# A change to a kernel

A Trainium2 kernel in Tile. Each change is traced through the code before it is run; then its result is given, and at the end why.

## The inputs

From the reference program:

~~~python
D_MODEL = 1024
BATCH = 1
SEQ = 1024
DEPTH = 2
DEC_BATCH = 8
DEC_SEQ = 1
PAST_LEN = 1024
PAGE_SIZE = 128
DIFF_HEADS = 4
DIFF_DK = D_MODEL // 16
DIFF_DV = 2 * DIFF_DK
GLA_HEADS = 4
GLA_DV = (D_MODEL - DIFF_HEADS * DIFF_DV) // GLA_HEADS
GLA_DK = GLA_DV // 2
GLA_GATE_RANK = 16
GLA_GATE_NORM = 16.0
GLA_CHUNK = 64
Q_BLOCK = 128
ROPE_THETA = 10000.0
D_FF = -(-8 * D_MODEL // (3 * 256)) * 256
EPS = 1e-6
COL_SIZES = (DIFF_HEADS * 2 * DIFF_DK, DIFF_HEADS * 2 * DIFF_DK, DIFF_HEADS * DIFF_DV,
             GLA_HEADS * GLA_DK, GLA_HEADS * GLA_DK, GLA_HEADS * GLA_DV, GLA_HEADS * GLA_DV,
             GLA_GATE_RANK)
D_IN = sum(COL_SIZES)
MIX_WIDTH = DIFF_HEADS * DIFF_DV + GLA_HEADS * GLA_DV
kernel_name = 'hybrid_diffattn_gla_decode_step'
_drawn_inputs = setup_inputs
def setup_inputs(seed: int = 0) -> dict:
    key = jax.random.key(seed)
    ks = jax.random.split(key, 20)
    n_pages = PAST_LEN // PAGE_SIZE
    n_used = DEC_BATCH * n_pages
    n_phys = n_used + max(1, n_used // 4)
    page_table = jax.random.permutation(ks[0], n_phys)[:n_used].reshape(DEC_BATCH, n_pages).astype(jnp.int32)
    f32 = jnp.float32
    nrm = lambda k, s: jax.random.normal(k, s, f32)
    gain = lambda k, s: 1.0 + 0.02 * nrm(k, s)
    return {
        'x_prompt': nrm(ks[1], (BATCH, SEQ, D_MODEL)),
        'x_sample': nrm(ks[2], (DEC_BATCH, DEC_SEQ, D_MODEL)),
        'cache_k': nrm(ks[3], (DEPTH, n_phys, PAGE_SIZE, DIFF_HEADS, 2, DIFF_DK)),
        'cache_v': nrm(ks[4], (DEPTH, n_phys, PAGE_SIZE, DIFF_HEADS, DIFF_DV)),
        'state_gla': nrm(ks[5], (DEPTH, DEC_BATCH, GLA_HEADS, GLA_DK, GLA_DV)),
        'page_table': page_table,
        'norm1': gain(ks[6], (DEPTH, D_MODEL)),
        'w_in': nrm(ks[7], (DEPTH, D_MODEL, D_IN)) * D_MODEL ** -0.5,
        'q_norm': gain(ks[8], (DEPTH, DIFF_DK)),
        'k_norm': gain(ks[9], (DEPTH, DIFF_DK)),
        'lambda_qk': 0.1 * nrm(ks[10], (DEPTH, 4, DIFF_DK)),
        'subln': gain(ks[11], (DEPTH, DIFF_DV)),
        'w_a2': nrm(ks[12], (DEPTH, GLA_GATE_RANK, GLA_HEADS * GLA_DK)) * GLA_GATE_RANK ** -0.5,
        'b_a': 0.1 * nrm(ks[13], (DEPTH, GLA_HEADS * GLA_DK)),
        'gla_norm': gain(ks[14], (DEPTH, GLA_DV)),
        'w_out': nrm(ks[15], (DEPTH, MIX_WIDTH, D_MODEL)) * MIX_WIDTH ** -0.5,
        'norm2': gain(ks[16], (DEPTH, D_MODEL)),
        'w_gu': nrm(ks[17], (DEPTH, D_MODEL, 2 * D_FF)) * D_MODEL ** -0.5,
        'w_down': nrm(ks[18], (DEPTH, D_FF, D_MODEL)) * D_FF ** -0.5,
    }
def setup_inputs(seed=0):
    import zlib
    import numpy as np
    out = dict(_drawn_inputs(seed))
    spreads = {}
    factors = {'q_norm': 3.765, 'subln': 3.418, 'gla_norm': 5.157, 'norm2': 3.099}
    for name, (base, spread) in spreads.items():
        noise = np.random.default_rng([zlib.crc32(name.encode()), seed]).standard_normal(out[name].shape)
        drawn = base * np.exp(spread * noise) if base else spread * noise
        out[name] = __import__('jax').numpy.asarray(drawn.astype(out[name].dtype))
    for name, factor in factors.items():
        out[name] = (out[name] * factor).astype(out[name].dtype)
    return out
~~~

## The kernel

This version passes the check below. Parts that the changes do not touch are left out, as marked.

~~~python
import math
from contextlib import ExitStack
import numpy as np
import concourse.bass as bass
import concourse.tile as tile
from concourse import mybir
from concourse._compat import with_exitstack
F32 = mybir.dt.float32
F32R = mybir.dt.float32r
BF16 = mybir.dt.bfloat16
I32 = mybir.dt.int32
U8 = mybir.dt.uint8
AF = mybir.ActivationFunctionType
ALU = mybir.AluOpType
AX = mybir.AxisListType
PSUM = bass.MemoryType.PSUM
DRAM = bass.MemoryType.DRAM
P = 128
DM = 1024
KD = DM // P
SEQ = 1024
NT = SEQ // P
NB = 8
TOK = SEQ + NB
CH = TOK // 3
HALF = 512
COLS = (HALF, HALF + NB)
WM = HALF + NB
PIECES = ((0, HALF), (HALF, HALF + WM // 2), (HALF + WM // 2, TOK))
TICK = 20
MIX_START = 24.0
DEPTH = 2
PAST = 1024
NPG = 8
NPHYS = 80
H = 4
DK = 64
DV = 128
RANK = 16
NPB = 5
LAG = 2
GRH = 3
VPOOL = (0, 2, 4, 6)
GSC = 1.0 / 16.0
DFF = 2816
NF = DFF // P
EPS = 1e-6
LEVELS = (64, 32, 16, 8, 4, 2)
C_Q, C_K, C_V = 0, 512, 1024
C_GQ, C_GK, C_GV, C_GG, C_GR = 1536, 1792, 2048, 2560, 3072
BIG = 3.0e38
def f(ap):
    return ap.bitcast(F32)
# ... lines 54 to 61 left out
):
    nc = tc.nc
    PE, ACT, DVE, POOL, SP = nc.tensor, nc.scalar, nc.vector, nc.gpsimd, nc.sync
    w_queues = (ACT, SP, SP)
    const = ctx.enter_context(tc.tile_pool(name="const", bufs=1))
    dram = ctx.enter_context(tc.tile_pool(name="dram", bufs=1, space=DRAM))
    def cst(name, shape, dt=F32):
        return const.tile(shape, dt, name=name, tag=name)
    def mm(out, lhsT, rhs, start, stop):
        PE.matmul(out, lhsT=lhsT, rhs=rhs, start=start, stop=stop, skip_group_check=True)
    def pe_t(out, in_, n):
        PE.matmul(out, lhsT=in_, rhs=ident[:n, :n], is_transpose=True)
    def act(out, in_, func, **kw):
        return ACT.activation(out, in_, func, **kw)
    clock = {"base": 0, "top": 0, "dense": 0.0, "mix": 0.0}
    def span_start():
        clock.update(base=tc.cur_priority + 10, top=0, dense=0.0, mix=0.0)
        marks.clear()
    def at(us):
        clock["top"] = max(clock["top"], tc.cur_priority)
        tc.cur_priority = clock["base"] + int(us * TICK)
    def dense(us):
        at(clock["dense"])
        clock["dense"] += us
    def mix(us):
        at(clock["mix"])
        clock["mix"] += us
    marks = []
    def mark_at(us, ahead=0):
        i = max([0] + [n for n, m in enumerate(marks) if m[0] <= us])
        return marks[max(0, i - ahead)]
    def behind(slot, ahead=0):
        return tc.issue_after(mark_at(clock["mix"], ahead)[slot].ins)
    def span_end():
        at(max(clock["dense"], clock["mix"]))
        tc.cur_priority = max(tc.cur_priority, clock["top"]) + 1
    last_silu = []
    preload = []
    def load_ln_exp():
        with ExitStack() as st:
            if last_silu:
                st.enter_context(tc.issue_after(last_silu[-1].ins))
            preload.append(ACT.preload_act_table_set("natural_log_exp_and_others"))
    def after_preload(ins):
        tc.add_manual_dep(ins.ins, preload[-1].ins.name,
                          mybir.DependencyInfo(mybir.DependencyClass.NoSync, mybir.DependencyReason.DATA), reason="act table")
    def tt(out, a, b, op, eng=None):
        return (eng or DVE).tensor_tensor(out, a, b, op=op)
    def stt(out, in0, scalar, in1, op0, op1, eng=None):
        (eng or DVE).scalar_tensor_tensor(out=out, in0=in0, scalar=scalar, in1=in1, op0=op0, op1=op1)
    def bc(ap, shape):
        return ap.to_broadcast(shape)
    ident = cst("ident", [P, P])
    SP.dma_start(ident, c_ident)
    ones_dm = cst("ones_dm", [P, P])
    DVE.memset(ones_dm, 1.0 / DM)
    ones_dv = cst("ones_dv", [P, P])
    DVE.memset(ones_dv, 1.0 / DV)
    ones_1 = cst("ones_1", [P, 1])
    DVE.memset(ones_1, 1.0)
    eps_t = cst("eps", [P, 1])
    DVE.memset(eps_t, EPS)
    nln64 = cst("nln64", [P, 1])
    DVE.memset(nln64, -math.log(DK))
    xH = cst("xH", [P, KD, TOK], F32R)
    xL = cst("xL", [P, KD, TOK], F32R)
    xs = cst("xs", [P, KD, 40], F32R)
    POOL.memset(f(xs), 0.0)
    ssq = cst("ssq", [P, TOK])
    rstd = cst("rstd", [P, TOK])
    rcol = cst("rcol", [P, NT + 1])
    r2 = cst("r2", [P, NT + 1])
    lnr = cst("lnr", [P, NT + 1])
    lnm = cst("lnm", [P, NT + 1])
    g1c = cst("g1c", [P, DEPTH, KD])
    g2c = cst("g2c", [P, DEPTH, KD])
    SP.dma_start(g1c, norm1.rearrange("l (k p) -> p l k", p=P))
    load_ln_exp()
    pt_sb = cst("pt_sb", [1, NB * NPG], I32)
    sel = cst("sel", [64, 32])
    cm = cst("cm", [64, 2])
    hsel = cst("hsel", [P, 2])
    lvl = cst("lvl", [P, len(LEVELS) + 2, 64], U8)
    subg = cst("subg", [P, DEPTH])
    glag = cst("glag", [P, DEPTH])
    bac = cst("bac", [P, DEPTH, 2])
    nlam = cst("nlam", [P, DEPTH])
    coef = cst("coef", [P, DEPTH, 2])
    dcoef = cst("dcoef", [64, DEPTH])
    lam_init = [0.8 - 0.6 * math.exp(-0.3 * l) for l in range(DEPTH)]
    subg1 = cst("subg1", [P, DEPTH])
    ssqc = cst("ssqc", [P, NT + 1])
    def col_stats(rows, cols, src, scale):
        after_preload(act(lnm[rows, cols], src, AF.Ln, scale=scale, bias=eps_t[rows]))
        act(rcol[rows, cols], lnm[rows, cols], AF.Exp, scale=-0.5)
        act(r2[rows, cols], lnm[rows, cols], AF.Exp, scale=-1.0, bias=nln64[rows])
        act(lnr[rows, cols], lnm[rows, cols], AF.Copy, scale=-0.5)
    def rms_rows(pool, psp, tag, ttag="nrt"):
        for t in range(3):
            sl = slice(t * CH, (t + 1) * CH)
            ps = psp.tile([P, 512], F32, name="nrm", tag=tag)
            mm(ps[:, :CH], ones_dm, ssq[:, sl], True, True)
            tmp = pool.tile([P, CH], F32, name="nrt", tag=ttag, bufs=1)
            after_preload(act(tmp, ps[:, :CH], AF.Ln, bias=eps_t))
            act(rstd[:, sl], tmp, AF.Exp, scale=-0.5)
    def rms_cols(X, psp, tag):
        ps = psp.tile([P, 512], F32, name="nrc", tag=tag)
        for i in range(4 * X, 4 * X + 4):
            mm(ps[:, i:i + 1], ssq[:, i * P:(i + 1) * P], ones_dm[:, 0:1], True, True)
        cols = slice(4 * X, 4 * X + 4)
        col_stats(slice(0, P), cols, ps[:, cols], 1.0)
        if X:
            mm(ps[0:NB, NT:NT + 1], ssq[:, SEQ:TOK], ones_dm[:, 0:1], True, True)
            cols = slice(NT, NT + 1)
            col_stats(slice(0, NB), cols, ps[0:NB, cols], 1.0)
    def prep_cols(wps, l, c0, ns, w, step, q=SP, gr=False, width=None):
        Hs, Ls = [], []
        n = ns * w + (RANK if gr else 0)
        width = width or n
        for k in range(KD):
            raw = wps[0].tile([P, width], F32, name="raw", tag="raw", bufs=4)
            if ns == 1:
                q.dma_start(raw, w_in[l, k * P:(k + 1) * P, c0:c0 + w])
            else:
                b0 = c0 - c0 % step
                q.dma_start(raw[:, :ns * w].rearrange("p (s c) -> p s c", s=ns),
                            w_in[l, k * P:(k + 1) * P, b0:b0 + ns * step]
                            .rearrange("p (s c) -> p s c", s=ns)[:, :, c0 % step:c0 % step + w])
            if gr:
                q.dma_start(raw[:, ns * w:n], w_in[l, k * P:(k + 1) * P, C_GR:C_GR + RANK])
            wh = wps[1].tile([P, width], F32R, name="wh", tag="wh", bufs=9)
            wl = wps[2].tile([P, width], F32R, name="wl", tag="wl", bufs=9)
            g = g1c[:, l, k:k + 1]
            act(wh[:, :n], raw[:, :n], AF.Copy, scale=g)
            stt(wl[:, :n], raw[:, :n], g, f(wh[:, :n]), ALU.mult, ALU.subtract)
            Hs.append(wh)
            Ls.append(wl)
        return Hs, Ls
    def gemm_tok(ps, n, Hs, Ls, i):
        for k in range(KD):
            if i < NT:
                ts = slice(i * P, (i + 1) * P)
                mm(ps[:, :n], xH[:, k, ts], Hs[k][:, :n], k == 0, False)
                mm(ps[:, :n], xL[:, k, ts], Hs[k][:, :n], False, False)
                mm(ps[:, :n], xH[:, k, ts], Ls[k][:, :n], False, k == KD - 1)
            else:
                mm(ps[0:40, :n], xs[:, k, :], Hs[k][:, :n], k == 0, False)
                mm(ps[0:40, :n], xs[:, k, :], Ls[k][:, :n], False, k == KD - 1)
    def gemm_feat(ps, c0, Hs, Ls, t):
        a, b = PIECES[t]
        for k in range(KD):
            mm(ps[:, :b - a], Hs[k][:, c0:c0 + P], xH[:, k, a:b], k == 0, False)
            mm(ps[:, :b - a], Hs[k][:, c0:c0 + P], xL[:, k, a:b], False, False)
            mm(ps[:, :b - a], Ls[k][:, c0:c0 + P], xH[:, k, a:b], False, k == KD - 1)
    scr_q = [dram.tile([NB, H * 2 * DK], F32, name=f"scr_q{l}") for l in range(DEPTH)]
    scr_sn = [dram.tile([NB, 2 * H], F32, name=f"scr_sn{l}") for l in range(DEPTH)]
    scr_gv = [dram.tile([NB, H * DV], F32, name=f"scr_gv{l}") for l in range(DEPTH)]
    scr_v = [dram.tile([NB, H * DV], F32, name=f"scr_v{l}") for l in range(DEPTH)]
    scr_oh = [[dram.tile([H, P, HALF], F32, name=f"scr_oh{l}{x}") for x in range(2)] for l in range(DEPTH)]
    scr_ol = [[dram.tile([H, P, HALF], F32, name=f"scr_ol{l}{x}") for x in range(2)] for l in range(DEPTH)]
    smp = ctx.enter_context(tc.tile_pool(name="smp", bufs=1))
    page_dma = []
    def layer(l):
        sn = smp.tile([NB, 2 * H], F32, name="sn", tag="sn")
        osf = smp.tile([P, 2 * H, NB], F32, name="osf", tag="osf")
        smc = smp.tile([P, 2, 3, NB], F32, name="smc", tag="smc")
        gsm = smp.tile([P, H, NB], F32, name="gsm", tag="gsm")
        if l:
            sample_cols()
        with ExitStack() as octx:
            with ExitStack() as mix_:
                pgp = mix_.enter_context(tc.tile_pool(name="pgp", bufs=1, reuse_waits="tile", side="right"))
                with ExitStack() as dctx:
                    wa2 = phase_d(l, dctx, sn, pgp)
                ogb = octx.enter_context(tc.tile_pool(name="ogb", bufs=1, reuse_waits="tile"))
                og1 = ogb.tile([P, H, WM], F32, name="og1", tag="og1")
                oga = octx.enter_context(ExitStack())
                ogp = oga.enter_context(tc.tile_pool(name="oga", bufs=1, reuse_waits="tile"))
                og0 = ogp.tile([P, H, HALF], F32, name="og0", tag="og0")
                ogs = (og0, og1)
                with ExitStack() as gctx:
                    phase_g(l, gctx, ogs, smc, gsm, wa2)
            with ExitStack() as pctx:
                psD = pctx.enter_context(tc.tile_pool(name="psD", bufs=2, space=PSUM, reuse_waits="tile"))
                psn = pctx.enter_context(tc.tile_pool(name="psn", bufs=2, space=PSUM, reuse_waits="tile"))
                psX = pctx.enter_context(tc.tile_pool(name="psX", bufs=2, space=PSUM, reuse_waits="tile"))
                wps = [pctx.enter_context(tc.tile_pool(name=n, bufs=1, reuse_waits="tile", side="right")) for n in ("wFr", "wFh", "wFl")]
                span_start()
                with ExitStack() as fctx:
                    with ExitStack() as actx:
                        ac = new_acc(actx)
                        cp = actx.enter_context(tc.tile_pool(name="dec", bufs=1, reuse_waits="tile", side="right"))
                        acc = out_half(l, 0, og0, osf, ac, wps, psD)
                        oga.close()
                        ffn_half(l, 0, acc, ac, wps, psD, psn, fctx)
                        clock["mix"] = MIX_START
                        decode(l, cp, osf, smc, gsm, psX)
                    actx = pctx.enter_context(ExitStack())
                    ac = new_acc(actx)
                    acc = out_half(l, 1, og1, osf, ac, wps, psD)
                ffn_half(l, 1, acc, ac, wps, psD, psn, actx)
                span_end()
    def load_page(dst, src, idx):
        with ExitStack() as st:
            if len(page_dma) >= 4:
                st.enter_context(tc.issue_after(page_dma[-4].ins))
            st.enter_context(behind(1))
            r = SP.value_load(pt_sb[0:1, idx:idx + 1], min_val=0, max_val=NPHYS - 1)
            page_dma.append(SP.dma_start(dst, src[bass.ds(r, 1)].rearrange("o p c -> (o p) c")))
    def load_consts(dp):
        def tmp(dt=F32):
            return dp.tile([P, SEQ], dt, name="ctmp", tag="wT", bufs=4)
        SP.dma_start(pt_sb, page_table)
        SP.dma_start(sel, c_sel)
        SP.dma_start(cm, c_cm)
        SP.dma_start(hsel, c_hsel)
        SP.dma_start(g2c, norm2.rearrange("l (k p) -> p l k", p=P))
        SP.dma_start(subg, subln.rearrange("l p -> p l"))
        SP.dma_start(glag, gla_norm.rearrange("l p -> p l"))
        SP.dma_start(bac, b_a.rearrange("l (k p) -> p l k", p=P))
        lq = tmp().rearrange("p (l c) -> p l c", l=DEPTH)[:, :, :4 * DK]
        SP.dma_start(lq, lambda_qk.rearrange("l a d -> (l a d)").unsqueeze(0).to_broadcast([P, DEPTH * 4 * DK]).rearrange("p (l c) -> p l c", l=DEPTH))
        lvi = tmp(I32)[:, :(len(LEVELS) + 2) * 64].rearrange("p (l c) -> p l c", c=64)
        SP.dma_start(lvi, c_lvl)
        DVE.tensor_copy(lvl, lvi)
        pr = tmp()[:, :DEPTH * 2 * DK].rearrange("p (l a d) -> p l a d", l=DEPTH, a=2)
        lv = lq.rearrange("p l (a b d) -> p l a b d", a=2, b=2)
        for l in range(DEPTH):
            tt(pr[:, l], lv[:, l, :, 0, :], lv[:, l, :, 1, :], ALU.mult)
        sm = tmp()[:, :DEPTH * 2].rearrange("p (l a) -> p l a", l=DEPTH)
        DVE.tensor_reduce(out=sm, in_=pr, axis=AX.X, op=ALU.add)
        after_preload(act(sm, sm, AF.Exp))
        for l in range(DEPTH):
            stt(nlam[:, l:l + 1], sm[:, l, 1:2], -lam_init[l], sm[:, l, 0:1], ALU.add, ALU.subtract)
            DVE.memset(coef[:, l, 0:1], 1.0)
            DVE.tensor_copy(coef[:, l, 1:2], nlam[:, l:l + 1])
            stt(dcoef[:, l:l + 1], cm[:, 1:2], nlam[0:64, l:l + 1], cm[:, 0:1], ALU.mult, ALU.add)
            DVE.tensor_scalar(out=subg1[:, l:l + 1], in0=subg[:, l:l + 1], scalar1=1.0 - lam_init[l], scalar2=None, op0=ALU.mult)
    def load_x(dp, psS, tiles):
        for i in tiles:
            n = P if i < NT else NB
            t0 = i * P
            xt = dp.tile([P, DM], F32, name="xt", tag="sc", bufs=4)
            SP.dma_start(xt[:n], x_prompt[t0:t0 + n, :] if i < NT else x_sample)
            for g in range(2):
                ps = psS.tile([P, 4, P], F32, name="ldps", tag="S")
# ... lines 308 to 310 left out
                act(xH[:, 4 * g:4 * g + 4, t0:t0 + n], ps[:, :, :n], AF.Copy)
                tt(xL[:, 4 * g:4 * g + 4, t0:t0 + n], ps[:, :, :n], f(xH[:, 4 * g:4 * g + 4, t0:t0 + n]), ALU.subtract)
            sq = dp.tile([P, 4, 256], F32, name="sq0", tag="wT", bufs=4).rearrange("p a b -> p (a b)")
            if i % 2:
# ... lines 315 to 324 left out
    def row_sums(psS):
        for i in range(NT + 1):
            n = P if i < NT else NB
            ps = psS.tile([P, 4, P], F32, name="ldps", tag="S")
            mm(ps[:, 0, :n], bc(ssqc[:n, i:i + 1], [n, P]), ident[:n, :n], True, True)
            act(ssq[:, i * P:i * P + n], ps[:, 0, :n], AF.Copy, scale=1.0 / P)
    def sample_cols():
        DVE.tensor_copy(xs[:, :, 0:NB], f(xH[:, :, SEQ:TOK]))
        DVE.tensor_copy(xs[:, :, 32:32 + NB], f(xL[:, :, SEQ:TOK]))
    def phase_d(l, dctx, sn, pgp):
        pp, dpa, wr, wh_, wl_, dpb = [dctx.enter_context(tc.tile_pool(name=n, bufs=1, reuse_waits="tile"))
                                      for n in ("dpp", "dpA", "wDr", "wDh", "wDl", "dpB")]
        wp = (wr, wh_, wl_)
        class Two:
            def tile(self, shape, dt, name, tag, bufs=2):
                return (dpa if tag in ("sc", "sqo", "zs", "v", "qhh") else dpb).tile(shape, dt, name=name, tag=tag, bufs=bufs)
        dp = Two()
        cg = pp.tile([P, NT + 1, 2, DK], F32, name="cg", tag="cg", bufs=1)
        sg = pp.tile([P, NT + 1, 2, DK], F32, name="sg", tag="sg", bufs=1)
        psS = dctx.enter_context(tc.tile_pool(name="psS", bufs=3, space=PSUM, reuse_waits="tile"))
        psT = dctx.enter_context(tc.tile_pool(name="psT", bufs=2, space=PSUM, reuse_waits="tile"))
        psg = dctx.enter_context(tc.tile_pool(name="psg", bufs=3, space=PSUM, reuse_waits="tile"))
        if l:
            rms_cols(0, psT, "T")
        def head(h):
# ... lines 350 to 356 left out
            def proj(i):
                n = P if i < NT else NB
                ps = psg.tile([P, 512], F32, name="psq", tag="g")
                gemm_tok(ps, nc_, Hs, Ls, i)
                if i == NT:
                    z = dp.tile([NB, 384 + RANK], F32, name="zs", tag="zs", bufs=1)
                    z2 = dp.tile([P, 512], F32, name="zs2", tag="sqo", bufs=1)[0:NB, :nc_]
# ... lines 364 to 368 left out
                qn = pp.tile([P, 256], F32, name="qn", tag="qn", bufs=2)
                ms = pp.tile([P, 4], F32, name="ms", tag="ms", bufs=2)
# ... lines 371 to 373 left out
                rs = pp.tile([P, 4], F32, name="rs", tag="rs", bufs=2)
                act(rs[:n], ms[:n], AF.Exp, scale=-0.5, bias=lnr[:n, i:i + 1])
                t2 = pp.tile([P, 256], F32, name="t2", tag="t2", bufs=1)
                qk = pp.tile([P, 256], F32, name="qk", tag="t1", bufs=2)
# ... lines 378 to 380 left out
                qs = src[:n, 0:256].rearrange(v22, a=2, m=2)
                tt(qk[:n].rearrange(v22, a=2, m=2), qs, bc(cg[:n, i, :, :].unsqueeze(2), [n, 2, 2, DK]), ALU.mult)
                tt(t2[:n].rearrange(v22, a=2, m=2), qs, bc(sg[:n, i, :, :].unsqueeze(2), [n, 2, 2, DK]), ALU.mult)
                tt(qk[:n].rearrange(vr, a=4, s=2), qk[:n].rearrange(vr, a=4, s=2),
                   t2[:n].rearrange(vr, a=4, s=2)[:, :, ::-1, :], ALU.add)
                tt(qk[:n].rearrange(v4, a=4), qk[:n].rearrange(v4, a=4), bc(rs[:n].unsqueeze(2), [n, 4, DK]), ALU.mult)
                v = dp.tile([P, DV], F32, name="v", tag="v", bufs=10)
                act(v[:n], src[:n, 256:384], AF.Copy, scale=rcol[:n, i:i + 1])
                if has_gr:
                    grt = pp.tile([P, RANK], F32, name="grt", tag="grt", bufs=2)
                    act(grt[:n], src[:n, 384:nc_], AF.Copy, scale=rcol[:n, i:i + 1])
                if i == NT:
                    if has_gr:
                        tp = psT.tile([P, 512], F32, name="tpgr", tag="T")
# ... lines 395 to 406 left out
                tp = psT.tile([P, 512], F32, name="tpqk", tag="T")
# ... lines 408 to 412 left out
                qhh = dp.tile([P, 2, P], F32R, name="qhh", tag="qhh", bufs=LAG + 2)
                ql = qlz[nql[0] % len(qlz)]
                nql[0] += 1
                act(qhh, bc(tp[:, 0:128].unsqueeze(1), [P, 2, P]), AF.Copy)
                for m in range(2):
                    r = slice(64 * m, 64 * m + 64)
                    tt(ql[r, m, :], tp[r, 0:128], f(qhh[r, m, :]), ALU.subtract)
                act(qhh[64:128, 0, :], tp[0:64, 0:128], AF.Copy)
                act(qhh[0:64, 1, :], tp[64:128, 0:128], AF.Copy)
                if i % 4 == 0:
                    kt[i // 4] = dp.tile([P, 2, 512], F32R, name="kt", tag="kt", bufs=3)
                kk = kt[i // 4]
                c = slice((i % 4) * P, (i % 4 + 1) * P)
                act(kk[:, :, c], bc(tp[:, 128:256].unsqueeze(1), [P, 2, P]), AF.Copy)
                tt(kk[64:128, 0, c], tp[0:64, 128:256], f(kk[0:64, 0, c]), ALU.subtract)
                tt(kk[0:64, 1, c], tp[64:128, 128:256], f(kk[64:128, 1, c]), ALU.subtract)
                qts[i] = (qhh, ql)
            wTs = []
            def attend(i):
                qhh, ql = qts.pop(i)
                n = (i + 1) * P
                sms = dp.tile([P, 2], F32, name="sms", tag="sms")
                scs = []
                for m in range(2):
                    sc = dp.tile([P, SEQ], F32, name="sc", tag="sc", bufs=4)
                    mx = dp.tile([P, 2], F32, name="mx", tag="mx", bufs=3)
                    for pi in range(0, n, 512):
                        w = min(512, n - pi)
                        ps = psS.tile([P, 512], F32, name="psS", tag="S")
# ... lines 442 to 452 left out
                rr = dp.tile([P, 2], F32, name="rr", tag="rr")
# ... lines 454 to 456 left out
                act(w_[:, :n], w_[:, :n], AF.Copy, scale=rr[:, 0:1])
                stt(w_[:, :n], scs[1][:, :n], rr[:, 1:2], w_[:, :n], ALU.mult, ALU.add)
                half = i % 2
                if half == 0:
                    wTs.clear()
                    for g in range(0, i + 2, 4):
                        wTs.append(dp.tile([P, 4, 256], F32, name="wT", tag="wT", bufs=4))
                for g in range(0, i + 1, 4):
                    c = min(4, i + 1 - g)
                    tp = psT.tile([P, 4, P], F32, name="tpw", tag="T")
# ... lines 467 to 470 left out
                if half == 1:
                    po = psT.tile([P, 512], F32, name="po", tag="T")
# ... lines 473 to 475 left out
                    if i == 1:
                        oraw.append(dp.tile([P, SEQ], F32, name="oraw", tag="oraw", bufs=1))
                    act(oraw[0][:, (i - 1) * P:(i + 1) * P], po[:, :256], AF.Copy)
            def finish():
                o = oraw[0]
                for t in range(2):
                    ts = slice(t * 512, (t + 1) * 512)
                    sqo = dp.tile([P, 512], F32, name="sqo", tag="sqo", bufs=1)
                    act(sqo, o[:, ts], AF.Square)
                    ps = psS.tile([P, 512], F32, name="psN", tag="S")
                    mm(ps, ones_dv, sqo, True, True)
                    act(sqo, ps, AF.Ln, bias=eps_t)
                    act(sqo, sqo, AF.Exp, scale=-0.5)
                    stt(o[:, ts], o[:, ts], subg1[:, l:l + 1], sqo, ALU.mult, ALU.mult)
                oh = dp.tile([P, SEQ], F32R, name="oh", tag="sc", bufs=4)
                ol = dp.tile([P, SEQ], F32R, name="ol", tag="sc", bufs=4)
                act(oh, o, AF.Copy)
                tt(ol, o, f(oh), ALU.subtract)
                for x in range(2):
                    SP.dma_start(scr_oh[l][x][h], f(oh[:, x * HALF:(x + 1) * HALF]))
# ... lines 496 to 504 left out
        gqk = pp.tile([P, 2, DK], F32, name="gqk", tag="gqk", bufs=1)
        SP.dma_start(gqk[:, 0, :], q_norm[l:l + 1, :].to_broadcast([P, DK]))
        SP.dma_start(gqk[:, 1, :], k_norm[l:l + 1, :].to_broadcast([P, DK]))
        for tab, src, one in ((cg, c_cos, c_cosn), (sg, c_sin, c_sinn)):
            for a in range(2):
                SP.dma_start(tab[:, 0:NT, a, :], src)
                SP.dma_start(tab[0:NB, NT, a, :], one)
                tt(tab[:, 0:NT, a, :], tab[:, 0:NT, a, :], bc(gqk[:, a, :].unsqueeze(1), [P, NT, DK]), ALU.mult, POOL)
                tt(tab[0:NB, NT, a, :], tab[0:NB, NT, a, :], gqk[0:NB, a, :], ALU.mult, POOL)
        mb = dp.tile([P, SEQ], BF16, name="mb", tag="mb", bufs=1)
        POOL.memset(mb, 0.0)
        POOL.affine_select(out=mb[:, SEQ - P:], in_=mb[:, SEQ - P:], pattern=[[-1, P]], base=0,
                           channel_multiplier=1, compare_op=ALU.is_ge, fill=-1.0e30)
        nql = [0]
        qlz = [dp.tile([P, 2, P], F32R, name=f"qlz{z}", tag=f"qlz{z}", bufs=1) for z in range(LAG + 2)]
        for z in qlz:
            POOL.memset(f(z), 0.0)
        wa2 = pgp.tile([RANK, 256], F32, name="wa2", tag="wa2")
        POOL.dma_start(wa2, w_a2[l])
        pending = []
        for h in range(H):
# ... lines 526 to 543 left out
    def phase_g(l, gctx, ogs, smc, gsm, wa2):
        gp, gpd, wr, wh_, wl_, gqp, gb_, gl, ge_ = [gctx.enter_context(tc.tile_pool(name=n, bufs=1, reuse_waits="tile"))
                                          for n in ("gp", "gpD", "wGr", "wGh", "wGl", "gqp", "gpB", "gpL", "gpE")]
        wp = (wr, wh_, wl_)
        psA = gctx.enter_context(tc.tile_pool(name="psA", bufs=2, space=PSUM, reuse_waits="tile"))
        psO = gctx.enter_context(tc.tile_pool(name="psOg", bufs=1, space=PSUM, reuse_waits="tile"))
        psX = gctx.enter_context(tc.tile_pool(name="psXg", bufs=1, space=PSUM, reuse_waits="tile"))
        psT = gctx.enter_context(tc.tile_pool(name="psTg", bufs=2, space=PSUM, reuse_waits="tile"))
        psg = gctx.enter_context(tc.tile_pool(name="psgg", bufs=2, space=PSUM, reuse_waits="tile"))
        gr = ssq[0:RANK, :]
        gqs = [(pl.tile([P, TOK], F32, name=f"gq{p}", tag=f"gq{p}"), pl.tile([P, TOK], F32, name=f"gk{p}", tag=f"gk{p}"))
               for p, pl in enumerate((gqp, gp))]
        qws = {}
        def proj_qk(p, c):
            if p not in qws:
                qws[p] = prep_cols(wp, l, C_GQ + p * P, 2, P, C_GK - C_GQ, q=w_queues[0])
            Hs, Ls = qws[p]
            dst, s = gqs[p][c], (DK ** -0.5, 1.0)[c]
            for t, (a, b) in enumerate(PIECES):
                ps = psg.tile([P, 512], F32, name="psqk", tag="g")
                gemm_feat(ps, c * P, Hs, Ls, t)
                stt(dst[:, a:b], ps[:, :b - a], s, rstd[:, a:b], ALU.mult, ALU.mult)
        gvs = {}
        rmask = gb_.tile([P, 512], BF16, name="rmask", tag="rmask")
        POOL.memset(rmask, 1.0)
        POOL.memset(rmask.rearrange("p (c t) -> p c t", t=P)[:, :, 0:1], 0.0)
        xqz = []
        for z in range(3):
            a = gl.tile([P, 2, 256], F32, name=f"xqz{z}", tag=f"xqz{z}")
            POOL.memset(a, 0.0)
            xqz.append(a)
        qtz = gp.tile([P, 2, 512], F32, name="qtz", tag="qtz")
        POOL.memset(qtz, 0.0)
        def gate_logits(p, g, o, n):
            ps = psT.tile([P, 512], F32, name="psl", tag="T")
            mm(ps[:, :n], wa2[:, p * P:(p + 1) * P], gr[:, o:o + n], True, True)
            ba = bac[:, l, p:p + 1]
            e = gb_.tile([P, 512], F32, name="ge", tag="gsq", bufs=2)
            act(e[:, :n], ps[:, :n], AF.Abs, bias=ba)
            act(e[:, :n], e[:, :n], AF.Exp, scale=-1.0)
            act(e[:, :n], e[:, :n], AF.Ln, bias=1.0)
            DVE.tensor_scalar(out=g[:, :n], in0=ps[:, :n], scalar1=ba, scalar2=0.0, op0=ALU.add, op1=ALU.min)
            tt(g[:, :n], g[:, :n], e[:, :n], ALU.subtract)
        vws = {}
        def proj_v(p, half):
# ... lines 589 to 593 left out
            for i in range(5 * half, min(5 * half + 5, NT + 1)):
                ps = psg.tile([P, 512], F32, name="psv", tag="g")
                gemm_tok(ps, 256, Hs, Ls, i)
                if i < NT:
                    v = gp.tile([P, 256], F32, name="gv", tag="gv", bufs=8)
                    act(v, ps[:, :256], AF.Copy, scale=rcol[:, i:i + 1])
                    out.append(v)
                else:
                    z = gb_.tile([NB, 256], F32, name="gvz", tag="gsq", bufs=2)
# ... lines 603 to 608 left out
        def level_mm(Xs, Xq):
            ps = psA.tile([P, 4, 2, 64], F32, name="psA", tag="A")
            for c in range(4):
                mm(ps[:, c], Xs[:, c * P:(c + 1) * P], Xq[:, :, c * 64:(c + 1) * 64], True, True)
            return ps
        def next_xq():
            cnt[0] += 1
            return xqz[(cnt[0] - 1) % 3]
        def gla_a(p, hf, part):
# ... lines 618 to 621 left out
            if part == 0:
# ... lines 623 to 627 left out
                b = gb_.tile([P, 512], F32, name="gb", tag="gb", bufs=2)
                g = ge_.tile([P, 512], F32, name="gg_", tag="gg_", bufs=1)
                gate_logits(p, g, h0, 512)
                DVE.tensor_tensor_scan(out=b, data0=rmask, data1=g, initial=0.0, op0=ALU.mult, op1=ALU.add)
                A = gp.tile([P, 8, P], F32, name="gA", tag="gA", bufs=2)
                POOL.memset(A, 0.0)
                gst[p, hf] = (b, A)
            b, A = gst[p, hf]
            for li in range(3 * part, 3 * part + 3):
# ... lines 637 to 639 left out
                v3 = lambda t: t.rearrange("p (n s m) -> p n s m", s=2, m=m)
                bm = bc(v3(b)[:, :, 0, m - 1:m], [P, nb, m])
                D = ge_.tile([P, 512], F32, name="gD", tag="gD", bufs=3)
                tt(v3(D)[:, :, 0, :], bm, v3(b)[:, :, 0, :], ALU.subtract)
                tt(v3(D)[:, :, 1, :], v3(b)[:, :, 1, :], bm, ALU.subtract)
                act(D, D, AF.Exp, scale=GSC)
                tt(v3(D)[:, :, 0, :], v3(kh)[:, :, 0, :], v3(D)[:, :, 0, :], ALU.mult)
# ... lines 647 to 657 left out
                av = A.rearrange("p c (n s m) -> p c n s m", s=2, m=m)[:, :, :, 1, :]
                mv = bc(lvl[:, li, :].rearrange("p (n m) -> p n m", m=m).unsqueeze(1), [P, 8, n2, m])
                DVE.copy_predicated(av, mv, ps.rearrange("p c e (n m) -> p (c e) n m", m=m))
            for odd in (1, 0) if part == 1 else ():
# ... lines 662 to 665 left out
                if odd:
                    xst = ge_.tile([P, 512], F32, name="gD1", tag="gD", bufs=3)
                    tt(v2(xst)[:, :, 1], v2(b)[:, :, 1], v2(b)[:, :, 0], ALU.subtract)
                    act(v2(xst)[:, :, 1], v2(xst)[:, :, 1], AF.Exp, scale=GSC)
                    tt(v2(xst)[:, :, 0], v2(kh)[:, :, 0], v2(xst)[:, :, 1], ALU.mult)
                    POOL.tensor_copy(v2(xst)[:, :, 1], v2(kh)[:, :, 1])
                for e in range(2):
                    r = slice(64 * e, 64 * e + 64)
                    POOL.tensor_copy(Xq[r, e, :], v2(qh)[r, :, odd])
                ps = level_mm(xst, Xq)
                av = A.rearrange("p c (n s) -> p c n s", s=2)[:, :, :, odd]
                DVE.copy_predicated(av, bc(lvl[:, li, :].unsqueeze(1), [P, 8, 64]), ps.rearrange("p c e t -> p (c e) t"))
        gS = {}
        gsv = {}
        def gla_o(p, hf, part):
            q, k = gqs[p]
            vts = gvs[p]
            if part == 0:
# ... lines 684 to 686 left out
                eb = gb_.tile([P, 512], F32, name="geb", tag="geb", bufs=1)
# ... lines 688 to 691 left out
                dec = gp.tile([P, 4], F32, name="gdec", tag="gdec", bufs=2)
                b4 = b.rearrange("p (c t) -> p c t", t=P)
                DVE.tensor_copy(dec, eb.rearrange("p (c t) -> p c t", t=P)[:, :, P - 1])
                kd = gb_.tile([P, 512], F32, name="gkd", tag="gkd", bufs=1)
                tt(kd.rearrange("p (c t) -> p c t", t=P), bc(b4[:, :, P - 1:P], [P, 4, P]), b4, ALU.subtract)
                act(kd, kd, AF.Exp, scale=GSC)
                tt(kd, kh, kd, ALU.mult)
                tp = psT.tile([P, 4, P], F32, name="tpk", tag="T")
                for c in range(4):
                    pe_t(tp[:, c, :], kd[:, c * P:(c + 1) * P], P)
                kT = gb_.tile([P, 4, P], F32, name="gkT", tag="gkT", bufs=1)
# ... lines 703 to 705 left out
            S = gS.get(p)
            for c in range(2 * part, 2 * part + 2):
                ci = hf * 4 + c
                v = vts[ci]
                po = psO.tile([P, 2, P], F32, name="poG", tag="O")
# ... lines 711 to 715 left out
                pu = psX.tile([P, 512], F32, name="puG", tag="X")
# ... lines 717 to 719 left out
                S2 = gpd.tile([P, P], F32, name="gS", tag="gS", bufs=2)
                if ci == 0:
                    DVE.tensor_copy(S2, pu[:, 0:P])
                else:
                    stt(S2, S, dec[:, c:c + 1], pu[:, 0:P], ALU.mult, ALU.add)
                S = S2
            gS[p] = S
            if hf + part == 2:
                SP.dma_start(gla_prompt[l, 2 * p:2 * p + 2].rearrange("h d v -> (h d) v"), S)
        def norm_part(src, n):
            sq = gb_.tile([P, 512], F32, name="gsq", tag="gsq", bufs=2)
# ... lines 731 to 734 left out
            ps = psT.tile([P, 512], F32, name="psgn", tag="T")
# ... lines 736 to 738 left out
            if len(src.shape) == 3:
                for h in range(src.shape[1]):
                    stt(src[:, h, :], src[:, h, :], glag[:, l:l + 1], sv[:, h, :], ALU.mult, ALU.mult)
            else:
                stt(src, src, glag[:, l:l + 1], sv, ALU.mult, ALU.mult)
        def gate_norm(p, t):
            for h in (2 * p, 2 * p + 1):
                norm_part(ogs[t][:, h, 0:HALF], HALF)
        def gate_mul(t):
            for e in range(2):
                o = ogs[t][:, 2 + e, 0:HALF]
                tt(o, o, gqs[0][e][:, t * HALF:(t + 1) * HALF], ALU.mult)
        gws = {}
        def gate_proj(p, e, ts=(0, 1, 2)):
# ... lines 753 to 756 left out
            for t in ts:
                ca, cb = PIECES[t]
                n = cb - ca
                ps = psg.tile([P, 512], F32, name="psgg", tag="g")
                gemm_feat(ps, e * P, Hs, Ls, t)
                y = gqs[0][e][:, ca:cb] if store else gpd.tile([P, HALF], F32, name="gy", tag="gy", bufs=1)[:, :n]
                tt(y, ps[:, :n], rstd[:, ca:cb], ALU.mult)
                a = gb_.tile([P, 512], F32, name="gya", tag="gsq", bufs=2)[:, :n]
                act(a, y, AF.Abs)
                act(a, a, AF.Exp, scale=-1.0)
                act(a, a, AF.Ln, bias=1.0)
                stt(a, y, 0.0, a, ALU.min, ALU.subtract)
                act(a, a, AF.Exp)
                tt(y, y, a, ALU.mult)
# ... lines 771 to 812 left out
    def new_acc(st):
        return st.enter_context(tc.tile_pool(name="acc", bufs=1, reuse_waits="tile", side="right"))
    def prep_tile(wps, src, nk):
        raw = wps[0].tile([P, KD, P], F32, name="raw", tag="raw", bufs=3)
        ld = SP.dma_start(raw[:, :nk, :], src.rearrange("(k p) c -> p k c", p=P))
        wh = wps[1].tile([P, KD, P], F32R, name="wh", tag="wh", bufs=3)
        wl = wps[2].tile([P, KD, P], F32R, name="wl", tag="wl", bufs=2)
        for k0 in range(0, nk, 4):
            ks = slice(k0, min(k0 + 4, nk))
            rh = act(wh[:, ks, :], raw[:, ks, :], AF.Copy)
            rl = tt(wl[:, ks, :], raw[:, ks, :], f(wh[:, ks, :]), ALU.subtract)
        marks.append((clock["dense"], ld, rh, rl))
        return wh, wl
    def gemm3(outs, wh, wl, ah, al, ks, first=True, last=True):
        for o, cs in outs:
            for k in ks:
                mm(o, wh[:, k, :], ah(k)[:, cs], first and k == ks[0], False)
                mm(o, wh[:, k, :], al(k)[:, cs], False, False)
                mm(o, wl[:, k, :], ah(k)[:, cs], False, last and k == ks[-1])
    def groups(X, items):
        step = 2 if X == 0 else 1
        return [items[i:i + step] for i in range(0, len(items), step)]
    def unit_outs(ps, X, u):
        if X == 0:
            return [(ps[:, u, :], slice(0, HALF))]
        return [(ps[:, i, :WM // 2], slice(i * WM // 2, (i + 1) * WM // 2)) for i in range(2)]
    def unit_view(t, X, n):
        return t if X == 0 else t[:, 0, :].rearrange("p (s w) -> p s w", s=2)
    def unit_ps(ps, X, n):
        return ps[:, :n, :] if X == 0 else ps[:, :, :WM // 2]
    def rms_half(X, psn):
        for o, (a, b) in enumerate(PIECES):
            if (o > 0) != bool(X):
                continue
            ps = psn.tile([P, 512], F32, name="nrm", tag="n")
            mm(ps[:, :b - a], ones_dm, ssq[:, a:b], True, True)
            after_preload(act(rstd[:, a:b], ps[:, :b - a], AF.Ln, bias=eps_t))
            act(rstd[:, a:b], rstd[:, a:b], AF.Exp, scale=-0.5)
    def new_x(acc, ac, X, j, g=None, eng=None):
        W = COLS[X]
        cs = slice(X * HALF, X * HALF + W)
        xn = acc[:, j, :W]
        if g is None:
            act(xH[:, j, cs], xn, AF.Copy)
            tt(xL[:, j, cs], xn, f(xH[:, j, cs]), ALU.subtract)
        else:
            act(xH[:, j, cs], xn, AF.Copy, scale=g)
            stt(xL[:, j, cs], xn, g, f(xH[:, j, cs]), ALU.mult, ALU.subtract)
        if j == 0:
            act(ssq[:, cs], xn, AF.Square)
        else:
            sq = ac.tile([P, WM], F32, name="nsq", tag="nsq", bufs=1)
            act(sq[:, :W], xn, AF.Square)
            tt(ssq[:, cs], ssq[:, cs], sq[:, :W], ALU.add, eng)
    def out_half(l, X, og, osf, ac, wps, psD):
        W = COLS[X]
        acc = ac.tile([P, KD, WM], F32, name="acc", tag="acc")
        with ExitStack() as st:
            op = st.enter_context(tc.tile_pool(name="op", bufs=1, reuse_waits="tile"))
            oA = [op.tile([P, H, WM], F32R, name=n, tag=n) for n in ("oHa", "oLa")]
            oB = [op.tile([P, H, WM], F32R, name=n, tag=n) for n in ("oHb", "oLb")]
# ... lines 874 to 876 left out
            for h in range(H):
                act(oB[0][:, h, :HALF], og[:, h, :HALF], AF.Copy)
                tt(oB[1][:, h, :HALF], og[:, h, :HALF], f(oB[0][:, h, :HALF]), ALU.subtract)
            if X:
                for a, t in enumerate((oA, oB)):
                    src = osf[:, a * H:(a + 1) * H, :]
                    act(t[0][:, :, HALF:WM], src, AF.Copy)
                    tt(t[1][:, :, HALF:WM], src, f(t[0][:, :, HALF:WM]), ALU.subtract)
            ah = lambda k: (oA if k < H else oB)[0][:, k % H, :W]
            al = lambda k: (oA if k < H else oB)[1][:, k % H, :W]
            for js in groups(X, list(range(KD))):
                ps = psD.tile([P, 2, 512], F32, name="psd", tag="d")
# ... lines 889 to 903 left out
    def ffn_half(l, X, acc, ac, wps, psD, psn, st):
        W = COLS[X]
        t0 = X * HALF
        last = l == DEPTH - 1
        fp = st.enter_context(tc.tile_pool(name="fp", bufs=1, reuse_waits="tile"))
# ... lines 909 to 912 left out
        def gates(c):
            sa = fp.tile([P, 4, WM], F32, name="sa", tag="sa", bufs=1)
            for fs in groups(X, chunks[c]):
                ps = psD.tile([P, 2, 512], F32, name="psd", tag="d")
# ... lines 917 to 924 left out
                tt(unit_view(sa[:, i0:i0 + n, :W], X, n), unit_ps(ps, X, n),
                   unit_view(bc(r, [P, n, W]), X, n), ALU.mult)
            n = len(chunks[c])
            last_silu.append(act(sa[:, :n, :W], sa[:, :n, :W], AF.Silu))
# ... lines 929 to 931 left out
        def ups(c, sa):
            hs = []
            for fs in groups(X, chunks[c]):
                ps = psD.tile([P, 2, 512], F32, name="psd", tag="d")
# ... lines 936 to 942 left out
                tb = fp.tile([P, g, W], F32, name="tb", tag="tb", bufs=1)[:, :n, :]
                tt(unit_view(tb, X, n), unit_ps(ps, X, n), unit_view(bc(r, [P, n, W]), X, n), ALU.mult)
                tt(tb, tb, sa[:, i0:i0 + n, :W], ALU.mult)
                hh = fp.tile([P, g, W], F32R, name="hh", tag="hh", bufs=6 // g)[:, :n, :]
                hl = fp.tile([P, g, W], F32R, name="hl", tag="hl", bufs=6 // g)[:, :n, :]
                act(hh, tb, AF.Copy)
                tt(hl, tb, f(hh), ALU.subtract)
                for u in range(n):
                    hs.append((hh[:, u, :], hl[:, u, :]))
            return hs
        def down(c, hs):
            fs = chunks[c]
            end = c == len(chunks) - 1
            if end and last:
                yall = fp.tile([P, 4, WM], F32, name="yall", tag="sa", bufs=1)
                ysall = fp.tile([P, 2 if X == 0 else 1, W], F32, name="ysall", tag="tb", bufs=1)
            for js in groups(X, list(range(KD))):
                ps = psD.tile([P, 2, 512], F32, name="psd", tag="d")
# ... lines 961 to 969 left out
                for j in js:
                    if not last:
                        new_x(acc, ac, X, j, eng=POOL)
                        continue
                    psy = psn.tile([P, 512], F32, name="psy", tag="n").rearrange("p (i t) -> p i t", t=P)
# ... lines 975 to 979 left out
                    if X:
                        pss = psn.tile([P, 512], F32, name="psys", tag="n")
# ... lines 982 to 994 left out
    def decode(l, cp, osf, smc, gsm, psX):
        vaccs = [cp.tile([P, H, DV], F32, name=f"vacc{z}", tag=f"vacc{z}") for z in range(3)]
        sall = cp.tile([P, NPG, NB, 2 * H], F32, name="sall", tag="sall")
        wall = cp.tile([P, NPG, 32], F32, name="wall", tag="wall")
        wnb = cp.tile([P, 32], F32, name="wnb", tag="wnb")
        osd = osf[:, 0:H, :]
        def page(src, b, j):
            pg = cp.tile([P, 512], F32, name="page", tag="page", bufs=NPB)
            load_page(pg, src, b * NPG + j)
            return pg
        def decode_k(b):
            qb = cp.tile([P, 512], F32, name="qbd", tag="qb", bufs=2)
            with behind(1):
                SP.dma_start(qb, scr_q[l][b:b + 1, :].to_broadcast([P, 512]))
            for j in range(NPG):
                mix(2.6)
                pg = page(cache_k[l], b, j)
                tt(pg, pg, qb, ALU.mult, POOL)
                with behind(3, 1):
                    DVE.tensor_reduce(out=sall[:, j, b, :], in_=pg.rearrange("p (h d) -> p h d", d=DK), axis=AX.X, op=ALU.add)
        def psx(name):
            return psX.tile([P, 512], F32, name=name, tag="X")
        def sample_gla(p):
# ... lines 1018 to 1020 left out
            for b0 in (0, 4):
                bs = slice(b0, b0 + 4)
                S0 = cp.tile(sh, F32, name="S0", tag="S0", bufs=1)
                vb = cp.tile(sh, F32, name="vb", tag="vb", bufs=2)
                mix(5)
                with behind(1):
                    for e in range(2):
                        h = 2 * p + e
                        SP.dma_start(S0[64 * e:64 * e + 64], state_gla[l, bs, h].rearrange("b d v -> d b v"))
                        SP.dma_start(vb[64 * e:64 * e + 64],
                                     scr_gv[l][bs, h * DV:(h + 1) * DV].unsqueeze(0).to_broadcast([64, 4, DV]))
                tt(S0, S0, bc(eg[:, bs].unsqueeze(2), sh), ALU.mult, POOL)
                tt(vb, vb, bc(k[:, bs].unsqueeze(2), sh), ALU.mult, POOL)
                tt(S0, S0, vb, ALU.add, POOL)
                with tc.issue_after(mark_at(clock["mix"] + 10)[1].ins):
                    for e in range(2):
                        SP.dma_start(gla_sample[l, bs, 2 * p + e].rearrange("b d v -> d b v"), S0[64 * e:64 * e + 64])
                tt(vb, S0, bc(q[:, bs].unsqueeze(2), sh), ALU.mult, POOL)
                vbs.append(vb)
            def out():
                ps = psx("pss")
                pv = ps[:, 0:16].rearrange("p (b e) -> p b e", e=2)
                for b in range(NB):
                    mm(pv[:, b, :], vbs[b // 4][:, b % 4, :], hsel, True, True)
                DVE.tensor_copy(osf[:, H + 2 * p:H + 2 * p + 2, :], pv.rearrange("p b e -> p e b"))
            return out
        def decode_softmax():
            s = DK ** -0.5
            snc = cp.tile([64, 1], F32, name="snc", tag="snc")
            SP.dma_start(snc, scr_sn[l].rearrange("b c -> (b c)").unsqueeze(1))
            mx = cp.tile([64, 4], F32, name="dmx", tag="dmx")
            pe_ = [cp.tile([P, 512], F32, name="dpe", tag="page", bufs=NPB)[0:64] for _ in range(2)]
# ... lines 1053 to 1059 left out
            nm = cp.tile([64, 1], F32, name="dnm", tag="dnm")
            DVE.tensor_reduce(out=nm, in_=mx[:, 0:3], axis=AX.X, op=ALU.max)
            DVE.tensor_scalar(out=nm, in0=nm, scalar1=-s, scalar2=None, op0=ALU.mult)
            sm = cp.tile([64, 3], F32, name="dsm", tag="dsm")
# ... lines 1064 to 1066 left out
            tot = cp.tile([64, 1], F32, name="dtot", tag="dtot")
# ... lines 1068 to 1077 left out
            wn = cp.tile([64, P], F32, name="dwn", tag="wn")
            DVE.tensor_copy(wn, bc(sm[:, 2:3], [64, P]))
            pn = psx("psn2")
            mm(pn[:, 0:32], wn, sel, True, True)
            vs = cp.tile([P, 512], F32, name="vs", tag="page", bufs=NPB)
# ... lines 1083 to 1087 left out
        def decode_v(b):
            acc = vaccs[b % 3]
            accp = cp.tile([P, H, DV], F32, name="vaccp", tag="qb", bufs=2)
            first = {0: True, 1: True}
            for j in range(NPG):
# ... lines 1093 to 1097 left out
                if on_pool:
# ... lines 1099 to 1103 left out
                    if not first[1]:
                        tt(accp, accp, p4, ALU.add, POOL)
                else:
                    for h in range(H):
                        with behind(3, 1):
                            if first[0]:
                                DVE.tensor_scalar(out=acc[:, h, :], in0=p4[:, h, :], scalar1=w4[:, h:h + 1], scalar2=None, op0=ALU.mult)
                            else:
                                stt(acc[:, h, :], p4[:, h, :], w4[:, h:h + 1], acc[:, h, :], ALU.mult, ALU.add)
                first[int(on_pool)] = False
            tt(acc, acc, accp, ALU.add, POOL)
            def out():
                ps = psx("psov")
                for h in range(H):
                    mm(ps[:, h:h + 1], acc[:, h, :], ones_1[:, 0:1], True, True)
                tt(osd[:, :, b], ps[:, 0:H], osd[:, :, b], ALU.add)
            return out
        def norm_s(o, g):
            sq = cp.tile([P, H * NB], F32, name="osq", tag="osq")
            o2 = o.rearrange("p h b -> p (h b)")
            act(sq, o2, AF.Square)
            ps = psx("pson")
            mm(ps[:, :H * NB], ones_dv, sq, True, True)
            act(sq, ps[:, :H * NB], AF.Ln, bias=eps_t)
            act(sq, sq, AF.Exp, scale=-0.5)
            stt(o2, o2, g, sq, ALU.mult, ALU.mult)
        for b in range(NB):
            decode_k(b)
# ... lines 1132 to 1152 left out
_INS = ['x_prompt', 'x_sample', 'cache_k', 'cache_v', 'state_gla', 'page_table', 'norm1', 'w_in', 'q_norm',
        'k_norm', 'lambda_qk', 'subln', 'w_a2', 'b_a', 'gla_norm', 'w_out', 'norm2', 'w_gu', 'w_down']
_VIEWS = {
# ... lines 1156 to 1159 left out
_OUTS = [
# ... lines 1161 to 1169 left out
    def tables(pos):
        ang = pos.astype(np.float32)[:, None] * freqs[None, :]
        c, s = np.cos(ang).astype(np.float32), np.sin(ang).astype(np.float32)
        return np.concatenate([c, c], 1), np.concatenate([s, -s], 1)
# ... lines 1174 to 1192 left out
def kernel(**inputs):
# ... lines 1194 to 1203 left out
    for name, a in arrays.items():
        args.append(nc.dram_tensor(name, a.shape, mybir.dt.from_np(a.dtype), kind="ExternalInput").ap())
    for i, (shape, _) in enumerate(_OUTS):
        args.append(nc.dram_tensor(f"out_{i}", shape, F32, kind="ExternalOutput").ap())
# ... lines 1208 to 1212 left out
~~~

## The check

Each version is built for the chip and then run in the instruction-level simulator with its race detector on. The run must end, and the outputs must be finite and agree with the reference within bounds. A version can fail by a data race, a semaphore race, a deadlock, NaN or inf, wrong values, a read of memory that it has not written, or a refusal by the build. The simulator fills memory that was never written with NaN and refuses most reads of bytes that still belong to an earlier tile. Tile gives a tile its slot at its first write; tiles of one tag take their slots in the order in which the code first writes them, while other ready work may be reordered; a deadlock over slots is found when the kernel is built.

## Change 1, to the kernel above

~~~diff
--- before.py
+++ after.py
@@ -193,7 +193,7 @@
             wl = wps[2].tile([P, width], F32R, name="wl", tag="wl", bufs=9)
             g = g1c[:, l, k:k + 1]
             act(wh[:, :n], raw[:, :n], AF.Copy, scale=g)
-            stt(wl[:, :n], raw[:, :n], g, f(wh[:, :n]), ALU.mult, ALU.subtract)
+            stt(wl[:, :n], raw[:, :n], g, f(wh[:, :n]), ALU.mult, ALU.subtract, POOL)
             Hs.append(wh)
             Ls.append(wl)
         return Hs, Ls
~~~

### Trace

1. The diff has one hunk, in `prep_cols`. The `stt` that fills `wl[:, :n]` gains a seventh positional argument, `POOL`. Buffers touched: `raw` (tag "raw", bufs=4), `wh` and `wl` (tags "wh" and "wl", bufs=9), and `g1c[:, l, k:k+1]`. No tag, shape, bank or index changes.

2. Does the argument reach the intended parameter? The signature is `def stt(out, in0, scalar, in1, op0, op1, eng=None)`. The call passes out=`wl`, in0=`raw`, scalar=`g`, in1=`f(wh)`, then mult, subtract, `POOL`, so the seventh is `eng`. The body evaluates `(eng or DVE).scalar_tensor_tensor(...)` with `POOL = nc.gpsimd`. The name is bound before `layer` calls anything, so no Python fault arises.

3. Does any operand sit in PSUM, which GpSimd cannot touch? `raw` comes from `wps[0]`, `wh` from `wps[1]`, `wl` from `wps[2]`. In `phase_g` these are `wr, wh_, wl_`, opened without `space=PSUM`; `phase_d` opens its three the same way. `g1c` is in the `const` pool. All four operands are SBUF, as the Trainium skill requires for this engine.

4. Partitions and shapes: every operand starts at partition 0 and spans 128, so each Q7 core reads its own 16 partitions. For `proj_qk`, ns=2, w=128, so n=256: out, in0 and in1 are [128,256] and the scalar is [128,1]. With `gr=True`, n grows by 16 and `width` equals n unless it is passed. The last trip, k=7, uses `g1c[:, l, 7:8]`, within KD=8.

5. Who writes the bytes before POOL reads them? `q.dma_start(raw...)` writes `raw`, in one or two DMAs; `act(wh[:, :n], ...)` on ACT writes `wh`; the early `SP.dma_start(g1c, ...)` writes the scalar. POOL must now wait on SP or ACT DMA completions and on the ACT instruction. Tile tracks accesses per tile and generates these waits. The bitcast `f(wh)` was already how in1 was named, and still aliases the same tile.

6. Who reads `wl` later? `gemm_tok` and `gemm_feat` use `Ls[k]` as a matmul operand on TensorE. That edge moves from DVE→PE to POOL→PE and is again generated. Could the stale-core hazard between consecutive Pool instructions bite? The preceding Pool work (`POOL.memset`, `tt(..., POOL)`, `affine_select`) writes other tiles, and neither `raw` nor `wh` is written by POOL in this function, so no cross-core read is added.

7. Could slots form a cycle? Per call there are 8 `raw` tiles over 4 slots. k=0..3 take slots 0..3; k=4 needs the release of k=0's `raw`, whose last reader is now the POOL instruction of k=0. That instruction needs `wh`(0), already produced by ACT, and a `wl` slot. `wl` has 9 slots for 8 per call; a second call's k=1 takes slot 0 once the first call's matmuls on `Ls[0]` have finished. Those matmuls wait for the first call's POOL instructions, which are earlier in code. POOL's other printed work in `phase_d`, the table multiplies, memsets, `affine_select` and `POOL.dma_start(wa2, ...)`, waits on small loads or on Pool's own memset and not on these matmuls. In `phase_g` the `POOL.tensor_copy` into `Xq` waits on projected q and k, which come from previously prepared weights. `head`'s call lines and the schedule interleaving in `gla_a` are partly left out; the printed lines show no backward edge.

8. Values: the operation is raw·g − wh in fp32, the same formula, written to an F32R tile. Does rounding differ on this engine? `wl` is the small remainder after `wh` took the leading part, so a differing last rounding of it is far below the scale of the product. ACT still makes `wh`. Every element of `wl[:, :n]` is written, and readers take `[:, :n]` or `c0:c0+P` within it.

9. Is the instruction legal on GpSimd? The printed kernel has no other `stt` on POOL; visible POOL arithmetic is `tensor_tensor`, as in `tt(S0, S0, ..., POOL)`. The helper's `eng` parameter is written to allow it. The Trainium skill does not say whether GpSimd takes `scalar_tensor_tensor`, nor with an F32R output. This stays the open risk, and it would show as a build refusal.

10. Shared port: POOL reads SBUF and DVE two-input instructions contend, which by the Trainium skill blocks one until the other ends. That costs time only.

11. Weighing: no race, slot or value fault follows from the printed lines. The riskiest new access is the POOL read of `f(wh)` and write of `wl`, closed by Tile's waits on the ACT write and before the PE read. The forecast is a pass, with refusal of the operation on this engine the main alternative.

Verdict before the run: it passes the check (chance of passing: 66 in 100).

### Result

The version was refused by the build.

~~~text
ValueError: I-205: Engine Pool is invalid for TensorScalarPtr instruction. Must be DVE. A scalar_tensor_tensor runs only on the Vector engine (DVE), and the compiler refuses the program. Use nc.vector.scalar_tensor_tensor
  line 500, in phase_d: heads = [head(0)]
  line 352, in head: Hs, Ls = prep_cols(wp, l, C_Q + h * P, 3, P, C_K - C_Q, gr=has_gr, width=384 + RANK)
  line 196, in prep_cols: stt(wl[:, :n], raw[:, :n], g, f(wh[:, :n]), ALU.mult, ALU.subtract, POOL)
  line 111, in stt: (eng or DVE).scalar_tensor_tensor(out=out, in0=in0, scalar=scalar, in1=in1, op0=op0, op1=op1)
~~~

## Trying a fix

Step 9 found it. Line 196 hands `POOL` to `stt`, line 111 issues `scalar_tensor_tensor`, and the build refuses that instruction, I-205, a TensorScalarPtr on Pool, at `head(0)`. The repair needs instructions Pool accepts: two `tensor_tensor` calls, with `g` broadcast, as `decode` already does.

~~~diff
--- before.py
+++ after.py
@@ -194,5 +194,6 @@
             g = g1c[:, l, k:k + 1]
             act(wh[:, :n], raw[:, :n], AF.Copy, scale=g)
-            stt(wl[:, :n], raw[:, :n], g, f(wh[:, :n]), ALU.mult, ALU.subtract, POOL)
+            tt(raw[:, :n], raw[:, :n], bc(g, [P, n]), ALU.mult, POOL)
+            tt(wl[:, :n], raw[:, :n], f(wh[:, :n]), ALU.subtract, POOL)
             Hs.append(wh)
             Ls.append(wl)
~~~

Both new instructions are `tensor_tensor`, which the kernel already runs on `POOL` with broadcast inputs. The product overwrites `raw` only after ACT has read it for `wh`, and the formula is unchanged. No tile or slot is added. The remaining risks are the F32R output `wl` written by Pool, and Pool's queue order against work in left-out lines. A pass is the likelier result. Chance of passing: 80 in 100.

The patched version passed the check.

The run confirms that two Pool `tensor_tensor` calls, with `g` broadcast, build and give values within bounds in the simulator, with `wl` written as F32R; it was not run on a chip. The patch cures the fault and keeps the arithmetic on `POOL`. It gives up the single fused instruction and the unscaled contents of `raw`, which nothing reads afterwards. The printed lines show no other `stt` call on Pool to mend.

## Why change 1 failed

The rule is the build's own: a `scalar_tensor_tensor` runs only on the Vector engine. Operand shapes, memories and timing play no part; the operation on that engine is refused by itself. Before the change the call passed no `eng`, so `(eng or DVE)` chose the Vector engine.

In the repair the multiply overwrites `raw`, so it must come after the `act` that reads `raw` into `wh`. It stands after it in the code, and Tile tracks that write-after-read.

On a chip. The build refuses this version, so no program exists and nothing reaches a chip.

The trace in hindsight. Step 9 reached the right place and left it open: it said that "The helper's `eng` parameter is written to allow it". That was assumed. A Python parameter only forwards a call and shows nothing of what the engine accepts; no other printed `stt` call passes an engine, while several `tt` calls pass `POOL`. Step 9 noted that pattern and predicted that the fault "would show as a build refusal", yet step 11 ranked it below a pass. The printed usage was evidence against the new form.

Step 2's "no Python fault arises" holds only for the name lookup: the call itself raised the `ValueError`. Step 6 is also loose: its list leaves out the printed `POOL.tensor_copy` calls, though no printed Pool work writes `raw` or `wh` in this version. In the patched version Pool does write `raw` and then reads it, but over the same partitions, so each core reads what it wrote itself. Step 8's claim about rounding could not be tested on the refused version; the patched version computes the remainder on Pool by other instructions and stayed within the bounds.

To carry over. When a change moves an operation to GpSimd, check that this very operation, not merely an elementwise one, is accepted there: `scalar_tensor_tensor` is refused on Pool, and a helper's engine argument is no evidence that it is allowed.
